# A change to a kernel

A Trainium2 kernel in raw Bass. Each change is traced through the code before it is run; then its result is given, and at the end why.

## The inputs

From the reference program:

~~~python
D_MODEL = 1024
BATCH = 1
SEQ = 2048
DEPTH = 1
CHUNK = 64
MIX_WIDTH = D_MODEL
CONV_WIDTH = MIX_WIDTH // 2
SSM_WIDTH = MIX_WIDTH - CONV_WIDTH
CONV_HEADS = 8
CONV_KERNEL = 31
SSM_GROUP = 16
SSM_GROUPS = SSM_WIDTH // SSM_GROUP
SSM_STATE = 64
DT_MIN = 1e-3
DT_MAX = 1e-1
IN_WIDTH = 2 * CONV_WIDTH + SSM_WIDTH
MOE_GROUPS = 4
EXPERTS_PER_GROUP = 8
N_EXPERTS = MOE_GROUPS * EXPERTS_PER_GROUP
TOP_K = 2
D_EXPERT = D_MODEL // 2
MOE_BLOCK = 128
EPS = 1e-6
kernel_name = "hybrid_conv_s5_hmoe_encoder"
~~~

The reference program's inputs, by name, type and shape:

~~~text
x: float32 [1, 2048, 1024]
g_mix: float32 [1, 1024]
w_in: float32 [1, 1024, 1536]
conv_w: float32 [1, 31, 512]
conv_b: float32 [1, 512]
conv_ln_g: float32 [1, 512]
conv_ln_b: float32 [1, 512]
ssm_lam_re: float32 [1, 32, 64]
ssm_lam_im: float32 [1, 32, 64]
ssm_log_dt: float32 [1, 32]
ssm_b_re: float32 [1, 32, 64, 16]
ssm_b_im: float32 [1, 32, 64, 16]
ssm_c_re: float32 [1, 32, 16, 64]
ssm_c_im: float32 [1, 32, 16, 64]
ssm_d: float32 [1, 512]
ssm_glu_w: float32 [1, 512, 512]
ssm_glu_b: float32 [1, 512]
g_branch: float32 [1, 1024]
w_out: float32 [1, 1024, 1024]
g_ffn: float32 [1, 1024]
w_router_group: float32 [1, 1024, 4]
b_router_group: float32 [1, 4]
w_router_expert: float32 [1, 1024, 32]
b_router_expert: float32 [1, 32]
w_gate: float32 [1, 32, 1024, 512]
w_up: float32 [1, 32, 1024, 512]
w_down: float32 [1, 32, 512, 1024]
g_final: float32 [1024]
~~~

## The kernel

This version passes the check below. Parts that the changes do not touch are left out, as marked.

~~~python
import math
from contextlib import ExitStack
import concourse.bass as bass
from concourse import mybir
FP32 = mybir.dt.float32
FP32R = mybir.dt.float32r
INT32 = mybir.dt.int32
ALU = mybir.AluOpType
ACT = mybir.ActivationFunctionType
AX = mybir.AxisListType
P = 128
EPS = 1e-6
SEQ, D = 2048, 1024
# ... lines 14 to 18 left out
T8 = 8
NK = SEQ // T8
KD = D // P
# ... lines 22 to 30 left out
class Chain:
    def __init__(self, engine, sem, base=0):
        self.engine, self.sem, self.base, self.n = engine, sem, base, 0
    def __call__(self, instruction):
        self.n += 1
        instruction.then_inc(self.sem, 1)
        self.engine.wait_ge(self.sem, self.base + self.n)
# ... lines 38 to 90 left out
def complex_mul(engine, step, outr, outi, ar, ai, br, bi, t, u):
    step(engine.tensor_tensor(t, ar, br, ALU.mult))
    step(engine.tensor_tensor(u, ai, bi, ALU.mult))
    step(engine.tensor_tensor(outr, t, u, ALU.subtract))
    step(engine.tensor_tensor(t, ar, bi, ALU.mult))
    step(engine.tensor_tensor(u, ai, br, ALU.mult))
    step(engine.tensor_tensor(outi, t, u, ALU.add))
def hybrid_encoder(nc, x, g_mix, w_in, conv_w, conv_b, conv_ln_g, conv_ln_b, lam_re, lam_im, log_dt,
# ... lines 99 to 118 left out
    with ExitStack() as ctx:
# ... lines 120 to 137 left out
        with ExitStack() as mixing:
            sb, _, _ = alloc(nc, mixing, "weights")
            weights = dict(wo_hi=sb("wo_hi", [P, KD, D], FP32R), wo_lo=sb("wo_lo", [P, KD, D], FP32R),
                           glu_hi=sb("glu_hi", [P, CT, SW], FP32R), glu_lo=sb("glu_lo", [P, CT, SW], FP32R))
            ssm(nc, scratch, decay8, weights, w_out, glu_w)
            mix(nc, scratch, ident, logits, weights, x, conv_ln_g, conv_ln_b, ssm_d, glu_b, g_branch,
                g_ffn, w_rg, b_rg, w_re, b_re_router)
        with ExitStack() as moe:
            weights = ExpertWeights(nc, moe, w_gate, w_up, w_down)
            route(nc, scratch, ident, logits, counts, weights)
            experts(nc, scratch, ident, counts, weights)
        final_norm(nc, scratch, g_final, out)
def load_column(nc, engine, to, vector):
    with nc.allow_non_contiguous_dma(reason="a short vector, read once"):
        return engine.dma_start(to, vector.rearrange("(c p) -> p c", p=P))
def alloc(nc, ctx, prefix):
    def sb(name, shape, dt=FP32):
        return ctx.enter_context(nc.sbuf_tensor(f"{prefix}_{name}", shape, dt))
    def ps(name, shape=(P, 512)):
        return ctx.enter_context(nc.psum_tensor(f"{prefix}_{name}", list(shape), FP32))
    def sem(name):
        return ctx.enter_context(nc.semaphore(f"{prefix}_{name}"))
    return sb, ps, sem
def semaphores_cleared_after(nc, ctx):
    taken = []
    def give_back():
        nc.all_engine_barrier()
        nc.clear_and_free_semaphores(taken)
        nc.all_engine_barrier()
    ctx.callback(give_back)
    def sem(name):
        taken.append(nc.alloc_semaphore(name=name))
        return taken[-1]
    return sem
def constants(nc, sem, ident, eye_turn):
    with ExitStack() as ctx:
        cleared, built = sem("const_cleared"), sem("const_built")
        block = ctx.enter_context(nc.Block())
        @block.gpsimd
        def _(pool):
            nc.gpsimd.memset(ident[:, :], 0.0).then_inc(cleared, 1)
            nc.gpsimd.memset(eye_turn[:, :], 0.0).then_inc(cleared, 1)
            pool.wait_ge(cleared, 2)
            step = Chain(pool, built)
            def diagonal(ap, base, fill):
                step(nc.gpsimd.affine_select(out=ap, in_=ap, compare_op=ALU.not_equal, fill=fill, base=-base,
                                             pattern=[[-1, ap.shape[1]]], channel_multiplier=1))
            diagonal(ident[:, :], 0, 1.0)
            diagonal(eye_turn[:, 0:P], 0, 1.0)
            diagonal(eye_turn[:, P:2 * P], NS, 1.0)
            diagonal(eye_turn[:, P:2 * P], -NS, -1.0)
def projection(nc, sem, scratch, x, g_mix, w_in, ident, conv_w, lagged, tables_st,
               lam_re, lam_im, log_dt, lam, pw_re, pw_im, decay8):
    RAW = 4
    NZ = 3 * CW
    x_rows = x.rearrange("(h k s) d -> s k h d", s=T8, h=2)
    w_rows = w_in.rearrange("(c p) n -> c p n", p=P)
    with ExitStack() as ctx:
        sb, ps, _ = alloc(nc, ctx, "proj")
        w_raw = sb("w_raw", [P, RAW, NZ])
        w_hi, w_lo = sb("w_hi", [P, KD, NZ], FP32R), sb("w_lo", [P, KD, NZ], FP32R)
        h_hi, h_lo = sb("h_hi", [P, 2, KD, NK], FP32R), sb("h_lo", [P, 2, KD, NK], FP32R)
        x_sb = sb("x_sb", [P, 2, 2, D])
        junk = sb("junk", [P, D])
        gain = sb("gain", [P, KD])
        stat = sb("stat", [P, 4, 2])
        sig = sb("sig", [P, 2, NK])
        s_out, u_out = sb("s_out", [P, CT, NK]), sb("u_out", [P, CT, NK])
        p_tr = [ps("p_tr0"), ps("p_tr1")]
        p_z = [ps(f"p_z{i}") for i in range(6)]
        taps, rev = sb("taps", [TAPS, CW]), sb("rev", [TAPS, TAPS])
        lam_rows, dt = sb("lam_rows", [GRP, 2, P]), sb("dt", [P, GRP])
        small, turn8 = sb("small", [P, 8, GRP]), sb("turn8", [P, 2, GRP])
        turn, tt = sb("turn", [P, 2, UG, NK]), sb("tt", [P, 2, UG, NK // 2])
        cleared, rev_done, params_in, taps_turned, taps_laid = (
            sem(n) for n in ("cleared", "rev_done", "params_in", "taps_turned", "taps_laid"))
        lam_turned, lam_read, base_own, turn8_ready, turns_own, turns_st = (
            sem(n) for n in ("lam_turned", "lam_read", "base_own", "turn8_ready", "turns_own", "turns_st"))
        turns_begun = sem("turns_begun")
        w_read = [sem(f"w_read{i}") for i in range(RAW)]
        w_hi_done, w_lo_done = sem("w_hi_done"), sem("w_lo_done")
        gain_in, x_in = sem("gain_in"), [sem("x_in0"), sem("x_in1")]
        squared, own, scaled = sem("squared"), sem("own"), sem("scaled")
        turned, hi_done, lo_done = sem("turned"), sem("hi_done"), sem("lo_done")
        z_done, z_free_s, sig_done, u_done = sem("z_done"), sem("z_free_s"), sem("sig_done"), sem("u_done")
# ... lines 223 to 234 stand in the diff
            sp.dma_start(x_sb[:, 0], x_rows[0]).then_inc(x_in[0], 16)
            sp.dma_start(taps[:, :], conv_w).then_inc(params_in, 16)
            for i, part in enumerate((lam_re, lam_im)):
                for h in range(2):
                    sp.dma_start(lam_rows[:, i, h * NS:(h + 1) * NS], part).then_inc(params_in, 16)
            sp.dma_start(dt[:, :], log_dt.partition_broadcast(P)).then_inc(params_in, 16)
            for c in range(KD):
                if c >= RAW:
                    sp.wait_ge(w_lo_done, c - RAW + 1)
                sp.dma_start(w_raw[:, c % RAW], w_rows[c]).then_inc(w_read[c % RAW], 16)
            sp.dma_start(x_sb[:, 1], x_rows[1]).then_inc(x_in[1], 16)
            sp.wait_ge(taps_laid, 1)
            for i in range(TB):
                sp.dma_start(scratch["toeplitz"].rearrange("t i g q j -> i (g q) t j")[i],
                             lagged[:, :, TB - 1 - i:3 * TB - 1 - i]).then_inc(tables_st, 16)
            s_v = scratch["s"].rearrange("(c p) s k -> s p c k", p=P)
            u_v = scratch["u"].rearrange("(c p) s k -> s p c k", p=P)
            def body(n, half, more):
                sp.wait_ge(z_free_s, n * 2 + 2)
                sp.dma_start(s_v[n], s_out[:, :, :]).then_inc(s_stored, 16)
                sp.wait_ge(u_done, n * CT + CT)
                sp.dma_start(u_v[n], u_out[:, :, :]).then_inc(u_stored, 16)
            with sp.Fori(0, PAIRS - 1) as i:
                for half in range(2):
                    n = i * 2 + half
                    sp.wait_ge(turned, n * 4 + 4)
                    sp.dma_start(x_sb[:, half], x_rows[n + 2]).then_inc(x_in[half], 16)
                    body(n, half, True)
            for n in (T8 - 2, T8 - 1):
                body(n, n % 2, True)
            sp.wait_ge(s_stored, 16 * T8)
            sp.wait_ge(u_stored, 16 * T8)
        @block.scalar
        def _(act):
            def square(n, half):
                act.wait_ge(x_in[half], (n - half) * 8 + 16)
                for h in range(2):
                    nc.scalar.activation(junk[:, :], x_sb[:, half, h], ACT.Square,
                                         accum_out=stat[:, 0, h:h + 1]).then_inc(squared, 1)
                    act.wait_ge(squared, n * 2 + h + 1)
            def highs(n, half, js):
                for j in js:
                    act.wait_ge(turned, n * 4 + j + 1)
                    for c in (2 * j, 2 * j + 1):
                        last = nc.scalar.activation(h_hi[:, half, c], p_tr[j % 2][:, (c % 2) * NK:(c % 2 + 1) * NK],
                                                    ACT.Copy, scale=gain[:, c:c + 1])
                    last.then_inc(hi_done, 1)
            def copy_ssm(n):
                for j in range(2):
                    act.wait_ge(z_done, n * 6 + j + 1)
                    if j == 0:
                        act.wait_ge(s_stored, n * 16)
                    nc.scalar.copy(s_out[:, 2 * j:2 * j + 2, :].rearrange("p c k -> p (c k)"),
                                   p_z[j][:, :]).then_inc(z_free_s, 1)
            def gates(n, js):
                for j in js:
                    act.wait_ge(z_done, n * 6 + 3 + j)
                    if j >= 2:
                        act.wait_ge(u_done, n * CT + j - 1)
                    nc.scalar.activation(sig[:, j % 2], p_z[2 + j][:, NK:2 * NK], ACT.Sigmoid).then_inc(sig_done, 1)
            act.wait_ge(gain_in, 16)
            square(0, 0)
            for c in range(KD):
                act.wait_ge(w_read[c % RAW], 16 * (c // RAW + 1))
                nc.scalar.copy(w_hi[:, c], w_raw[:, c % RAW]).then_inc(w_hi_done, 1)
                if c == 0:
                    highs(0, 0, range(4))
            def body(n, half, more):
                if more:
                    square(n + 1, 1 - half)
                copy_ssm(n)
                for js in ((0, 1), (2, 3)):
# ... lines 307 to 313 stand in the diff
            G.memset(rev[:, :], 0.0).then_inc(cleared, 1)
            G.memset(lagged[:, :, :], 0.0).then_inc(cleared, 1)
            pool.wait_ge(cleared, 2)
            G.affine_select(out=rev[:, :], in_=rev[:, :], compare_op=ALU.not_equal, fill=1.0,
                            base=-(TAPS - 1), pattern=[[1, TAPS]], channel_multiplier=1).then_inc(rev_done, 1)
            pool.wait_ge(turn8_ready, 1)
            for i, one in enumerate((1.0, 0.0)):
                G.memset(turn[:, i, :, 0:1], one)
            turn_steps = 2 + 6 * int(math.log2(NK))
            with pool.Fori(0, NU) as n:
                step = Chain(pool, turns_own, n * turn_steps)
                pool.wait_ge(turns_st, n * 32)
                pool.sem_inc(turns_begun, 1)
                for i in range(2):
                    t8 = turn8[:, i, :].rearrange("p (u g) -> p u g", g=UG)[:, bass.ds(n, 1)]
                    step(G.tensor_copy(turn[:, i, :, 1:2], t8.rearrange("p u g -> p g u")))
                m = 1
                while m < NK:
                    w = min(m, NK - 1 - m)
                    at_m = [turn[:, i, :, m:m + 1].broadcast_to([P, UG, w]) for i in range(2)]
                    known = [turn[:, i, :, 1:1 + w] for i in range(2)]
                    new = [turn[:, i, :, m + 1:m + 1 + w] for i in range(2)]
                    complex_mul(G, step, *new, *at_m, *known, tt[:, 0, :, 0:w], tt[:, 1, :, 0:w])
                    m *= 2
                assert step.n == turn_steps
                pool.sem_inc(turns_begun, 1)
                for i, name in enumerate(("twc", "tws")):
                    pool.dma_start(scratch[name].rearrange("p (u g) m -> u p g m", g=UG)[n], turn[:, i]).then_inc(turns_st, 16)
            pool.wait_ge(turns_st, 32 * NU)
        @block.vector
        def _(dve):
            V = nc.vector
            def chunk_turn():
                step = Chain(dve, base_own)
                scr = [small[:, i, :] for i in range(8)]
                exp_precise(nc, step, dt[:, :], dt[:, :], scr[0], scr[1], scr[2])
                mag, sn, cs = scr[3], scr[4], scr[5]
                step(V.tensor_tensor(scr[6], lam[:, 0, :], dt[:, :], ALU.mult))
                exp_precise(nc, step, mag, scr[6], scr[0], scr[1], scr[2])
                step(V.tensor_tensor(scr[6], lam[:, 1, :], dt[:, :], ALU.mult))
                sincos_precise(nc, step, sn, cs, scr[6], scr[0], scr[1])
                step(V.tensor_tensor(pw_re[:, 1, :], mag, cs, ALU.mult))
                step(V.tensor_tensor(pw_im[:, 1, :], mag, sn, ALU.mult))
                step(V.tensor_tensor(scr[6], mag, mag, ALU.mult))
                step(V.tensor_tensor(scr[7], scr[6], scr[6], ALU.mult))
                step(V.tensor_tensor(decay8[:, :], scr[7], scr[7], ALU.mult))
                for _ in range(3):
                    step(V.tensor_tensor(scr[0], sn, sn, ALU.mult))
                    step(V.scalar_tensor_tensor(out=sn, in0=sn, scalar=2.0, in1=cs, op0=ALU.mult, op1=ALU.mult))
                    step(V.tensor_scalar(cs, scr[0], -2.0, 1.0, ALU.mult, ALU.add))
                step(V.tensor_tensor(scr[0], sn, sn, ALU.mult))
                step(V.tensor_tensor(scr[1], cs, cs, ALU.mult))
                step(V.tensor_tensor(scr[0], scr[0], scr[1], ALU.add))
                step(V.tensor_scalar(scr[0], scr[0], -0.5, 1.5, ALU.mult, ALU.add))
                step(V.tensor_tensor(turn8[:, 0, :], cs, scr[0], ALU.mult))
                step(V.tensor_tensor(turn8[:, 1, :], sn, scr[0], ALU.mult))
                V.engine_nop().then_inc(turn8_ready, 1)
            def scale_x(n, half):
                step = Chain(dve, own, n * (RSQRT_STEPS + 1))
                dve.wait_ge(squared, n * 2 + 2)
                a = stat[:, 1]
                step(nc.vector.tensor_scalar(a, stat[:, 0], 1.0 / D, EPS, ALU.mult, ALU.add))
                rsqrt(nc, step, stat[:, 3], a, stat[:, 2], stat[:, 0])
                for h in range(2):
                    last = nc.vector.tensor_scalar(x_sb[:, half, h], x_sb[:, half, h], stat[:, 3, h:h + 1], None, ALU.mult)
                last.then_inc(scaled, 1)
            def lows(n, half, js):
                for j in js:
                    dve.wait_ge(hi_done, n * 4 + j + 1)
                    for c in (2 * j, 2 * j + 1):
                        last = nc.vector.scalar_tensor_tensor(
                            out=h_lo[:, half, c], in0=p_tr[j % 2][:, (c % 2) * NK:(c % 2 + 1) * NK],
                            scalar=gain[:, c:c + 1], in1=h_hi[:, half, c].bitcast(FP32),
                            op0=ALU.mult, op1=ALU.subtract)
                    last.then_inc(lo_done, 1)
            def glu(n, js):
                for j in js:
                    dve.wait_ge(sig_done, n * CT + j + 1)
                    if j == 0:
                        dve.wait_ge(u_stored, n * 16)
                    nc.vector.tensor_tensor(u_out[:, j], p_z[2 + j][:, 0:NK], sig[:, j % 2], ALU.mult).then_inc(u_done, 1)
            dve.wait_ge(gain_in, 16)
            scale_x(0, 0)
            dve.wait_ge(lam_turned, 1)
            nc.vector.tensor_copy(lam[:, :, :].rearrange("p i g -> p (i g)"), p_tr[1][:, 0:2 * GRP]).then_inc(lam_read, 1)
            dve.wait_ge(cleared, 2)
            dve.wait_ge(taps_turned, 1)
            nc.vector.tensor_copy(lagged[:, :, TB - 1:TB - 1 + TAPS],
                                  p_z[5][:, 0:P].rearrange("p (t l) -> p t l", t=CT)[:, :, 0:TAPS]).then_inc(taps_laid, 1)
            for c in range(KD):
                dve.wait_ge(w_hi_done, c + 1)
                nc.vector.tensor_tensor(w_lo[:, c], w_raw[:, c % RAW], w_hi[:, c].bitcast(FP32),
# ... lines 406 to 412 stand in the diff
                for js in ((0, 1), (2, 3)):
# ... lines 414 to 420 stand in the diff
                pe.wait_ge(scaled, n + 1)
                for j in js:
                    if j >= 2:
                        pe.wait_ge(lo_done, n * 4 + j - 1)
                    for c in (2 * j, 2 * j + 1):
                        for h in range(2):
                            at = (c % 2) * NK + h * P
                            last = nc.tensor.transpose(p_tr[j % 2][:, at:at + P], x_sb[:, half, h, c * P:(c + 1) * P], ident[:, :])
                    last.then_inc(turned, 1)
            units = [(8, 9), (10, 11), (0, 4), (1, 5), (2, 6), (3, 7)]
            def product(o, m, c, half, start=None, stop=None):
                whi, wlo = w_hi[:, c, m * P:(m + 1) * P], w_lo[:, c, m * P:(m + 1) * P]
                nc.tensor.matmul(o, whi, h_hi[:, half, c], start=c == 0 if start is None else start, stop=False)
                nc.tensor.matmul(o, whi, h_lo[:, half, c], start=False, stop=False)
                return nc.tensor.matmul(o, wlo, h_hi[:, half, c], start=False, stop=c == KD - 1 if stop is None else stop)
            def first_products():
                pe.wait_ge(lo_done, 4)
                for c in range(KD):
                    pe.wait_ge(w_lo_done, c + 1)
                    for j, blocks in enumerate(units):
                        for b, m in enumerate(blocks):
                            last = product(p_z[j][:, b * NK:(b + 1) * NK], m, c, 0,
# ... lines 443 to 449 stand in the diff
                    if j == 0:
                        pe.wait_ge(z_free_s, n * 2)
                        pe.wait_ge(u_done, n * CT)
                    for b, m in enumerate(blocks):
                        o = p_z[j][:, b * NK:(b + 1) * NK]
                        for c in range(KD):
                            last = product(o, m, c, half)
                    last.then_inc(z_done, 1)
                    if more and j in (1, 3):
                        transposes(n + 1, 1 - half, (j - 1, j))
            pe.wait_ge(params_in, 16 * 6)
            for i in range(2):
                last = nc.tensor.transpose(p_tr[1][:, i * GRP:(i + 1) * GRP], lam_rows[:, i, :], ident[0:GRP, 0:GRP])
            last.then_inc(lam_turned, 1)
            pe.wait_ge(rev_done, 1)
            for t in range(CT):
                last = nc.tensor.matmul(p_z[5][:, t * 32:t * 32 + TAPS], taps[:, t * P:(t + 1) * P], rev[:, :],
                                        start=True, stop=True)
            last.then_inc(taps_turned, 1)
            pe.wait_ge(lam_read, 1)
            transposes(0, 0, range(4))
            pe.wait_ge(taps_laid, 1)
            first_products()
            products(1, 1, True)
            with pe.Fori(1, PAIRS - 1) as i:
                products(i * 2, 0, True)
                products(i * 2 + 1, 1, True)
            products(T8 - 2, 0, True)
            products(T8 - 1, 1, False)
def convolution_and_tables(nc, scratch, conv_b, tables_st, ident, eye_turn, lam, pw_re, pw_im,
                           b_re, b_im, c_re, c_im):
    NB = SEQ // TB
    QB = 512 // NB
    BANKS = 32 // QB
    NP = T8 + 1
    FREE_TILES = CT - NU // BANKS
    with ExitStack() as ctx:
        sb, ps, sem = alloc(nc, ctx, "conv")
        toep = sb("toep", [P, 2, 32, 2, P])
        bias = sb("bias", [P, CT])
        u = sb("u", [P, T8, NK])
        ut = sb("ut", [P, 2, 1 + NB, 32])
        o = sb("o", [P, NB, 32])
        yt, y = sb("yt", [P, NK, T8]), sb("y", [P, 2, T8, NK])
        p_o = ps("p_o", (P, BANKS, 512))
        b_in, cleared, cleared_dve, ut_cleared = (sem(n) for n in ("b_in", "cleared", "cleared_dve", "ut_cleared"))
        u_in, toep_in = sem("u_in"), [sem("toep_in0"), sem("toep_in1")]
        turned, product, copied, back, made = (sem(n) for n in ("turned", "product", "copied", "back", "made"))
        stored = [sem("stored0"), sem("stored1")]
        b_raw, bb = sb("b_raw", [P, 2, GRP, GC]), sb("bb", [P, 2, GRP, GC])
        c_rows, c_cols = sb("c_rows", [P, 2, CT, P]), sb("c_cols", [P, 2, GRP * GC])
        tmp = sb("tmp", [P, 2, GRP, GC])
        small, wide = sb("small", [P, 8, GRP]), sb("wide", [P, 2, T8 // 2, GRP])
        in_re, in_im = sb("in_re", [P, GRP, NP]), sb("in_im", [P, GRP, NP])
        out_re, out_im = sb("out_re", [P, GRP, NP]), sb("out_im", [P, GRP, NP])
        v = sb("v", [P, UG, T8, GC])
        o1 = sb("o1", [P, UG, NP, GC])
        vt = sb("vt", [P, UG, NP, GC])
        w12, o2 = sb("w12", [P, UG, 2 * P]), sb("o2", [P, UG, P])
        kern = sb("kern", [GC, UG, LAGS * GC])
        p_w = [ps("p_w0"), ps("p_w1")]
        p_k, p_oo = ps("p_k"), ps("p_oo")
        loaded, own, v_own = sem("loaded"), sem("own"), sem("v_own")
        c_turned, c_ready, factors_ready = sem("c_turned"), sem("c_ready"), sem("factors_ready")
        v_ready, products_done, tab_copied = sem("v_ready"), sem("products_done"), sem("tab_copied")
        kern_clear = sem("kern_clear")
        st_w, st_o1, st_o2, st_k = (sem(n) for n in ("st_w", "st_o1", "st_o2", "st_k"))
        block = ctx.enter_context(nc.Block())
        LOADS = 4 + 4
        @block.gpsimd
        def _(pool):
            for half in range(2):
                nc.gpsimd.memset(toep[:, half, 16:].rearrange("p q h o -> p (q h o)"), 0.0).then_inc(cleared, 1)
            nc.gpsimd.memset(kern[:, :, :], 0.0).then_inc(kern_clear, 1)
        @block.sync
        def _(sp):
            u_v = scratch["u"].rearrange("(t p) s k -> t p s k", p=P)
            sp.dma_start(u[:, :, :], u_v[0]).then_inc(u_in, 16)
            load_column(nc, sp, bias[:, :], conv_b).then_inc(b_in, 16)
            sp.wait_ge(tables_st, 16 * TB)
# ... lines 530 to 550 left out
            with sp.Fori(0, NU) as n:
# ... lines 552 to 561 left out
        def _(dve):
# ... lines 563 to 615 left out
            def units(first, end):
# ... lines 617 to 626 left out
                with dve.Fori(first, end) as n:
# ... lines 628 to 687 left out
        def _(act):
# ... lines 689 to 716 left out
            for t in range(CT):
                with act.Fori(0, BANKS) as i:
# ... lines 719 to 724 left out
def ssm(nc, scratch, decay8, weights, w_out, glu_w):
    SG = GRP // CT
    SLOTS = SG // 2
    with ExitStack() as ctx:
# ... lines 729 to 754 left out
        def over_blocks(engine, body):
            with engine.Fori(0, CT // 2) as i:
# ... lines 757 to 761 left out
        def _(sp):
# ... lines 763 to 781 left out
            def body(i, half, blocks, next_pieces):
                if next_pieces or half == 0:
                    for q in range(PR):
                        sp.wait_ge(wo_lo_done, i * 8 + (4 * half + q + 1))
                        load_piece(i + half, 1 - half, q)
                if next_pieces or half == 0:
                    sp.wait_ge(glu_lo_done, i * 2 + (half + 1))
                    sp.dma_start(glu_raw[:, :], glu_rows[i * 2 + (half + 1)]).then_inc(glu_in, 16)
                if blocks:
                    sp.wait_ge(y_done, (i * 2 + half + 1) * PR)
                    load(i * 2 + half + 2, half)
# ... lines 793 to 797 left out
            with sp.Fori(0, CT // 2 - 1) as i:
# ... lines 799 to 803 left out
        def _(pe):
# ... lines 805 to 816 left out
            def body(n, i, half, more=True):
                for q in range(PR):
                    if q + 1 < PR:
                        drive_of(n, i, half, q + 1)
                    elif more:
                        drive_of(n + 1, i + half, 1 - half, 0)
                    if q == 0:
                        pe.wait_ge(out_loaded[half], (i + 1) * 16 * OUT_LOADS)
                    out_of(n, half, q)
# ... lines 826 to 840 left out
            with pe.Fori(0, CT // 2 - 1) as i:
# ... lines 842 to 885 left out
            def body(n, i, half):
                for q in range(PR):
                    m = n * PR + q
                    bank = q % 2
                    gs = slice(2 * q, 2 * q + 2)
                    pool.wait_ge(scanned, 2 * m + 2)
                    if q >= 2:
                        pool.wait_ge(y_done, m - 1)
                    else:
                        pool.wait_ge(y_done, n * PR)
                    nc.gpsimd.tensor_tensor(e1[:, bank, :, 1:NK + 1], state[:, bank], twc[:, half, gs], ALU.mult).then_inc(e_done, 1)
                    nc.gpsimd.tensor_tensor(e2[:, bank, :, 1:NK + 1], state[:, bank], tws[:, half, gs], ALU.mult).then_inc(e_done, 1)
# ... lines 898 to 901 left out
            def body(n, i, half):
                for q in range(PR):
                    m = n * PR + q
                    if q % 2 == 0:
                        act.wait_ge(y_stored[q // 2], n * T8 * 16)
                    act.wait_ge(y_done, m + 1)
                    nc.scalar.copy(y[:, 2 * q:2 * q + 2, :].rearrange("p g k -> p (g k)"), p_y[q % 2][:, :]).then_inc(y_copied, 1)
                    if q == 0:
                        for k in range(PR):
                            act.wait_ge(wo_in[k], n * 16 + 16)
                            nc.scalar.copy(piece(weights["wo_hi"], i, half, k), wo_raw[:, k]).then_inc(wo_hi_done, 1)
                        act.wait_ge(glu_in, n * 16 + 16)
                        nc.scalar.copy(weights["glu_hi"][:, bass.ds(n, 1)].squeeze(1), glu_raw[:, :]).then_inc(glu_hi_done, 1)
                    if q % 2 == 1:
                        act.wait_ge(y_copied, m + 1)
                        gs = slice(2 * q - 2, 2 * q + 2)
                        for s in range(T8):
                            act.dma_start(y_v[n][s][:, gs], y[s * GC:(s + 1) * GC, gs]).then_inc(y_stored[q // 2], 16)
# ... lines 920 to 922 left out
def wait(engine, sem, value):
    if not isinstance(value, int) or value > 0:
        engine.wait_ge(sem, value)
def mix(nc, scratch, ident, logits, weights, x, ln_g, ln_b, ssm_d, glu_b, g_branch, g_ffn,
# ... lines 927 to 930 left out
    with ExitStack() as ctx:
# ... lines 932 to 936 left out
        wr, br = sb("wr", [P, KD, NL]), sb("br", [P, NL])
# ... lines 938 to 947 left out
        cat_hi, cat_lo = sb("cat_hi", [P, 2, KD, TN], FP32R), sb("cat_lo", [P, 2, KD, TN], FP32R)
        x_sb, x2, h = sb("x_sb", [P, 2, D]), sb("x2", [P, 2, D]), sb("h", [P, 2, D])
        junk, hT = sb("junk", [P, D]), sb("hT", [P, KD, P])
# ... lines 951 to 969 left out
        def over_steps(engine, body):
            body(0, 0)
            body(1, 1)
            with engine.Fori(0, (T8 - 4) // 2) as i:
# ... lines 974 to 1007 left out
            def body(n, par):
                if not last_step(n) and not (isinstance(n, int) and n == T8 - 1):
                    sp.wait_ge(ln_tr, n * 2 + 2)
                    load_front(n + 1)
                    sp.wait_ge(yg_done, n + 1)
                    load_ssm(n + 1)
                if not first(n):
                    for t in range(2):
                        q = n * 2 - 2 + t
                        sp.wait_ge(h_done, q + 1)
                        sp.dma_start(rows("acc")[n - 1][t], x2[:, t]).then_inc(x2_st[t], 16)
                        sp.dma_start(rows("h")[n - 1][t], h[:, t]).then_inc(h_st[t], 16)
                        if not last_step(n):
                            sp.dma_start(x_sb[:, t], x_rows[n][t]).then_inc(x_ld[t], 16)
# ... lines 1022 to 1027 left out
        def _(pool):
            nc.gpsimd.memset(ones[:, :], 1.0).then_inc(ones_done, 1)
            nc.gpsimd.memset(zero[:, :], 0.0).then_inc(zeroed, 1)
            with pool.Fori(0, T8) as n:
# ... lines 1032 to 1081 left out
            def body(n, par):
                if not last_step(n):
                    front1(n)
                if not first(n) and not (isinstance(n, int) and n == 1):
                    logit(n * 2 - 3, 1)
                if not last_step(n):
                    front2(n, par)
                if not first(n):
                    tile_square(n * 2 - 2, 0)
                if not last_step(n):
                    front3(n, par)
                if not first(n):
                    logit(n * 2 - 2, 0)
                    tile_square(n * 2 - 1, 1)
# ... lines 1096 to 1177 left out
            def body(n, par):
                if not last_step(n):
                    front1(n)
                if not first(n):
                    sums(n - 1)
                    out_tile(n * 2 - 2, n - 1, 0)
                    if not (isinstance(n, int) and n == 1):
                        logit(n * 2 - 3, 1)
                if not last_step(n):
                    front2(n, par)
                if not first(n):
                    out_tile(n * 2 - 1, n - 1, 1)
                    logit(n * 2 - 2, 0)
# ... lines 1191 to 1193 left out
        def _(pe):
# ... lines 1195 to 1212 left out
            def glu(n):
                pe.wait_ge(yg_lo_done, n + 1)
                for b, bank in enumerate((pa, pb)):
                    if b == 1:
                        pe.wait_ge(yc_done, n * CT + 2)
                    for m in (2 * b, 2 * b + 1):
                        o = bank[:, (m % 2) * TN:(m % 2 + 1) * TN]
                        for c in range(CT):
                            ms = slice(m * P, (m + 1) * P)
                            nc.tensor.matmul(o, glu_hi[:, c, ms], yg_hi[:, c], start=c == 0, stop=False)
                            nc.tensor.matmul(o, glu_hi[:, c, ms], yg_lo[:, c], start=False, stop=False)
                            last = nc.tensor.matmul(o, glu_lo[:, c, ms], yg_hi[:, c], start=False, stop=c == CT - 1)
                    last.then_inc(glu_done, 1)
# ... lines 1226 to 1249 left out
            def logit(q, t, sums_n):
# ... lines 1251 to 1258 left out
                for c in range(KD):
                    last = nc.tensor.matmul(pd[:, 64:64 + NL], hT[:, c], wr[:, c], start=c == 0, stop=c == KD - 1)
# ... lines 1261 to 1263 left out
            def body(n, par):
                if not last_step(n):
                    ln_in(n)
                if not first(n):
                    sums(n - 1)
                    out_tile(n * 2 - 2, n - 1, 0, 1 - par)
                    if not (isinstance(n, int) and n == 1):
                        if not last_step(n):
                            pe.wait_ge(yn_done, n + 1)
                        logit(n * 2 - 3, 1, n)
                if not last_step(n):
                    ln_out(n)
                    glu(n)
                if not first(n):
                    out_tile(n * 2 - 1, n - 1, 1, 1 - par)
                    if not last_step(n):
                        pe.wait_ge(yc_done, n * CT + CT)
                        pe.wait_ge(glu_sig, n * 2 + 1)
                    logit(n * 2 - 2, 0, n)
            over_steps(pe, body)
            logit(2 * T8 - 1, 1, T8)
class ExpertWeights:
# ... lines 1286 to 1297 left out
    def load(self, engine, e, u):
        for h in range(self.HALVES):
            piece = slice(4 * h, 4 * h + 4)
            source = self.views[u][e][:, piece] if u < 2 else self.views[u][e][:, h]
            engine.dma_start(self.raw[u][:, piece], source).then_inc(self.raw_in[u], 16)
# ... lines 1303 to 1307 left out
    def split_lo(self, engine, tensor_tensor, e, u):
        for h in range(self.HALVES):
            piece = slice(4 * h, 4 * h + 4)
            engine.wait_ge(self.hi_done[u], e * self.HALVES + h + 1)
# ... lines 1312 to 1317 left out
        before, ones = sb("before", [P, P]), sb("ones", [P, P])
# ... lines 1319 to 1464 left out
def experts(nc, scratch, ident, counts, weights):
    HALVES = weights.HALVES
    hi, lo, w_lo = weights.hi, weights.lo, weights.lo_done
    with ExitStack() as ctx:
# ... lines 1469 to 1471 left out
        xh, xl = sb("xh", [P, KD, P], FP32R), sb("xl", [P, KD, P], FP32R)
# ... lines 1473 to 1484 left out
        def over_blocks(engine, body, before=None, flags=False):
            with engine.Fori(0, NE) as e:
                n = engine.value_load(counts[0:1, 0, bass.ds(e, 1)], min_val=1, max_val=SEQ // P)
                start = engine.value_load(counts[0:1, 1, bass.ds(e, 1)], min_val=0, max_val=NBLK)
                last = engine.value_load(counts[0:1, 2, bass.ds(e, 1)], min_val=1, max_val=3 * NBLK) if flags else None
                with engine.Fori(0, n) as j:
                    body(start + j, e, j, last)
        @block.sync
        def _(sp):
            with sp.Fori(1, NE - 1) as e:
# ... lines 1495 to 1514 left out
            def body(b, e, j, last):
                pool.wait_ge(x_in, b * 16 + 32)
                pool.sem_inc(gathers, 1)
                load_ids(b + 2)
                pool.wait_ge(scattered, b * 16 + 16)
                pool.sem_inc(scatters, 1)
                pool.dma_start(ids_s[:, :], table[b]).then_inc(ids_s_in, 16)
                pool.wait_ge(x_turned, b * 2 + 4)
                gather(b + 2)
                pool.wait_ge(ids_s_in, b * 16 + 16)
                pool.wait_ge(y_done, b * 2 + 2)
                pool.sem_inc(scatters, 1)
                nc.gpsimd.indirect_dma_start(out=scratch["acc"][:, :],
                                             out_offset=bass.IndirectOffsetOnAxis(ap=ids_s[:, 0:1], axis=0),
                                             in_=y[:, :], in_offset=None, compute_op=ALU.add).then_inc(scattered, 16)
# ... lines 1530 to 1541 left out
            def body(b, e, j, last):
                act.wait_ge(gate_done, b + 1)
                nc.scalar.activation(sil[:, :], p_gate[:, :], ACT.Silu).then_inc(sil_done, 1)
                with act.If(j == last - 1):
                    weights.split_hi(act, e + 1, 0)
                with act.Else():
                    pass
                act.wait_ge(hid_turned, b + 1)
                nc.scalar.copy(hh[:, :, :].rearrange("p c t -> p (c t)"), p_hid[:, :]).then_inc(hid_hi, 1)
                turn_x(b + 1)
                with act.If(j == last - 1):
                    weights.split_hi(act, e + 1, 1)
                with act.Else():
                    pass
                act.wait_ge(ids_s_in, b * 16 + 16)
                for i in range(2):
                    act.wait_ge(down_done, b * 2 + i + 1)
                    nc.scalar.activation(y[:, i * 512:(i + 1) * 512], p_y[i][:, :], ACT.Copy,
                                         scale=ids_s[:, 1:2].bitcast(FP32)).then_inc(y_done, 1)
                with act.If(j == last - 1):
                    weights.split_hi(act, e + 1, 2)
                with act.Else():
                    pass
# ... lines 1565 to 1574 left out
            def body(b, e, j, last):
                dve.wait_ge(sil_done, b + 1)
                dve.wait_ge(up_done, b + 1)
                V.tensor_tensor(hid[:, :], p_up[:, :], sil[:, :], ALU.mult).then_inc(hid_done, 1)
                dve.wait_ge(hid_hi, b + 1)
                V.tensor_tensor(hl[:, :, :].rearrange("p c t -> p (c t)"), p_hid[:, :],
                                hh[:, :, :].rearrange("p c t -> p (c t)").bitcast(FP32), ALU.subtract).then_inc(hid_lo, 1)
                turn_x(b + 1)
                with dve.If(j == last - 1):
                    for u in range(3):
                        weights.split_lo(dve, V.tensor_tensor, e + 1, u)
                with dve.Else():
                    pass
            over_blocks(dve, body, flags=True)
        @block.tensor
        def _(pe):
# ... lines 1591 to 1601 left out
            def body(b, e, j, last):
                pe.wait_ge(x_lo, b * 2 + 2)
                for u, bank, done in ((0, p_gate, gate_done), (1, p_up, up_done)):
                    if u == 0:
                        wait(pe, hid_done, b)
                    for c in range(KD):
                        if c % 4 == 0:
                            pe.wait_ge(w_lo[u], e * HALVES + c // 4 + 1)
                        last_mm = product(bank, e, u, xh[:, c], xl[:, c], c, c, c == KD - 1)
# ... lines 1611 to 1625 left out
def final_norm(nc, scratch, g_final, out):
    with ExitStack() as ctx:
# ... lines 1628 to 1638 left out
        def over_groups(engine, body):
            with engine.Fori(0, NI // 2) as j:
# ... lines 1641 to 1643 left out
        def _(sp):
# ... lines 1645 to 1656 left out
            with sp.Fori(0, NI // 2 - 1) as j:
# ... lines 1658 to 1665 left out
            def body(n, j, half):
                act.wait_ge(scales_read, n + 1)
                for i in range(NB):
                    act.wait_ge(x_in[half][i], j * 16 + 16)
                    nc.scalar.activation(junk[:, :], x[:, half, i], ACT.Square, accum_out=st[:, 0, i:i + 1]).then_inc(squared, 1)
                    act.wait_ge(squared, n * NB + (i + 1))
# ... lines 1672 to 1674 left out
            def body(n, j, half):
                step = Chain(dve, own, n * (1 + RSQRT_STEPS))
                dve.wait_ge(squared, n * NB + NB)
                step(nc.vector.tensor_scalar(st[:, 1], st[:, 0], 1.0 / D, EPS, ALU.mult, ALU.add))
                dve.sem_inc(scales_read, 1)
                rsqrt(nc, step, scale[:, :], st[:, 1], st[:, 2], st[:, 3])
                wait(dve, stored[half], j * (16 * NB))
                for i in range(NB):
                    nc.vector.scalar_tensor_tensor(out=o[:, half, i], in0=x[:, half, i], scalar=scale[:, i:i + 1],
                                                   in1=gain[:, :], op0=ALU.mult, op1=ALU.mult).then_inc(made, 1)
# ... lines 1685 to 1707 left out
~~~

## The check

Each version is built for the chip and then run in the instruction-level simulator with its race detector on. The run must end, and the outputs must be finite and agree with the reference within bounds. A version can fail by a data race, a semaphore race, a deadlock, NaN or inf, wrong values, a read of memory that it has not written, or a refusal by the build. The simulator fills memory that was never written with NaN and refuses most reads of bytes that still belong to an earlier tile.

## Change 1, to the kernel above

~~~diff
--- before.py
+++ after.py
@@ -223,12 +223,6 @@
         s_stored, u_stored = sem("s_stored"), sem("u_stored")
         block = ctx.enter_context(nc.Block())
         PAIRS = T8 // 2
-        def over_tiles(engine, body):
-            with engine.Fori(0, PAIRS - 1) as i:
-                body(i * 2, 0, True)
-                body(i * 2 + 1, 1, True)
-            body(T8 - 2, 0, True)
-            body(T8 - 1, 1, False)
         @block.sync
         def _(sp):
             load_column(nc, sp, gain[:, :], g_mix).then_inc(gain_in, 16)
@@ -307,7 +301,16 @@
                     if more:
                         highs(n + 1, 1 - half, js)
                     gates(n, js)
-            over_tiles(act, body)
+            square(1, 1)
+            highs(1, 1, range(4))
+            copy_ssm(0)
+            gates(0, range(4))
+            body(1, 1, True)
+            with act.Fori(1, PAIRS - 1) as i:
+                body(i * 2, 0, True)
+                body(i * 2 + 1, 1, True)
+            body(T8 - 2, 0, True)
+            body(T8 - 1, 1, False)
         @block.gpsimd
         def _(pool):
             G = nc.gpsimd
@@ -406,7 +409,6 @@
                                         ALU.subtract).then_inc(w_lo_done, 1)
                 if c == 0:
                     lows(0, 0, range(4))
-            chunk_turn()
             def body(n, half, more):
                 if more:
                     scale_x(n + 1, 1 - half)
@@ -414,7 +416,16 @@
                     if more:
                         lows(n + 1, 1 - half, js)
                     glu(n, js)
-            over_tiles(dve, body)
+            scale_x(1, 1)
+            lows(1, 1, range(4))
+            glu(0, range(4))
+            chunk_turn()
+            body(1, 1, True)
+            with dve.Fori(1, PAIRS - 1) as i:
+                body(i * 2, 0, True)
+                body(i * 2 + 1, 1, True)
+            body(T8 - 2, 0, True)
+            body(T8 - 1, 1, False)
         @block.tensor
         def _(pe):
             def transposes(n, half, js):
@@ -443,7 +454,8 @@
                                            start=c == 0 and b == 0, stop=c == KD - 1 and b == 1)
                         if c == KD - 1:
                             last.then_inc(z_done, 1)
-                transposes(1, 1, range(4))
+                    if c >= KD - 3 and c < KD - 1:
+                        transposes(1, 1, range(2 * (c - KD + 3), 2 * (c - KD + 3) + 2))
             def products(n, half, more):
                 pe.wait_ge(lo_done, n * 4 + 4)
                 for j, blocks in enumerate(units):
~~~

### Trace

1. The diff, in order.
   - Hunk 1 removes `over_tiles`.
   - Hunk 2 (ScalarE) replaces `over_tiles(act, body)` with a hand-written tile 0 (`square(1, 1)`, `highs(1, 1, range(4))`, `copy_ssm(0)`, `gates(0, range(4))`), `body(1, 1, True)`, a loop from i=1, and tiles 6 and 7. It touches squared, turned, hi_done, z_done, z_free_s, sig_done, u_done; stat, h_hi, s_out, sig.
   - Hunk 3 (VectorE) removes the early `chunk_turn()`.
   - Hunk 4 (VectorE) puts `scale_x(1, 1)`, `lows(1, 1, range(4))`, `glu(0, range(4))`, then `chunk_turn()`, then the same tile sequence.
   - Hunk 5 (TensorE) moves `transposes(1, 1, ...)` into the c loop of `first_products`, two j at a time. It touches p_tr, turned, and the waits on scaled and lo_done.

2. Name check for hunk 1. `over_tiles` was called only by the scalar and vector blocks; both calls are replaced. The sync and tensor blocks have their own loops. No line of `projection` is unprinted: 406 to 412, 414 to 420 and 443 to 449 are all in the diff. The name closes.

3. Tile coverage. PAIRS = 4, so `Fori(1, 3)` gives i = 1, 2, hence n = 2, 3, 4, 5. With tile 0 by hand, body(1), body(6) and body(7), each n occurs once. TensorE has `first_products`, `products(1)`, i = 1, 2, then 6 and 7: the same. Halves are n % 2 throughout.

4. Trips of the new condition, KD = 8. `c >= 5 and c < 7`: c=5 gives `range(0, 2)`, c=6 gives `range(2, 4)`. So j = 0, 1, 2, 3 each occur once, and turned goes from 4 to 8. The `if` stands at the level of the `for j` loop, so it runs after all six units of that c. `last` inside `transposes` is local, so the z_done increments at c=7 keep their matmuls.

5. Can TensorE hang at c=5? It needs `pe.wait_ge(scaled, 2)`. That comes from `scale_x(1, 1)`, now after all eight w_lo subtractions, and it waits squared >= 4. ScalarE supplies squared 3 and 4 from `square(1, 1)`, after all eight w_hi copies, with `x_in[1]` >= 16. SP issues that load after the weight loads, which wait only on w_lo_done up to 4. The weight path needs TensorE only for `transposes(0, 0, range(4))` and the taps, both issued before `first_products`. No edge returns to c=5, so scaled reaches 2.

6. Can it hang at c=6? For j=2 the wait is lo_done >= 4+2-1 = 5, for j=3 it is 6. `highs(1, 1)` j=0 needs turned >= 5, issued at the end of c=5; it gives hi_done 5, and `lows` then gives lo_done 5. j=1 likewise gives 6. ScalarE and VectorE both have their four-j loops here with no z_done wait before them. Had `copy_ssm(0)` stood before `highs`, its z_done wait could only be met at c=7, closing a cycle; the new order puts `highs` first. At j=2, 3 they need turned 7 and 8, issued before c=7. The cycle does not exist.

7. After c=7. z_done reaches 6. `copy_ssm(0)` waits 1 and 2, then `gates(0)` waits 3, 4, 5, 6. For j=2 gates waits u_done >= 1; `glu(0)` j=0 supplies it once sig_done is 1. For j=3 it waits u_done 2, from glu j=1. This alternation ends with sig_done 4 and u_done 4.

8. Does the transpose traffic disturb the open sums? p_z occupies six banks and p_tr two others. The Trainium skill's PSUM page says a `first_mm` clears bits only in its own bank and quadrants. The transposes write p_tr, so partial sums in p_z keep their bits.

9. Bank clashes in p_tr. At c=5, j=0 and j=1 overwrite banks last read by `lows(0, 0)` j=2 and 3; `pe.wait_ge(lo_done, 4)` at the top of `first_products` closes this. At c=6, lo_done 5 and 6 release each bank after VectorE has read it, and VectorE read only after hi_done. One engine at a time holds each bank.

10. Operand writes: h_hi and h_lo half 1 are written while products read half 0. They are disjoint, and `products(1, 1, True)` waits lo_done >= 8. x_sb half 1 is read by the transposes after scaled 2, which follows both VectorE scalings. SP reloads half 1 only after turned >= 8. TensorE page: matmuls complete in program order, so 8 covers all transposes.

11. Is `stat` safe? `square(2, 0)` overwrites `stat[:, 0]`, which `rsqrt` of tile 1 uses. ScalarE reaches it after `highs(1, 1)` has waited turned 5, which follows scaled 2. For tile 1 over tile 0, `highs(0, 0)` waits on turned, which needs scaled 1. Both are ordered. The `own` bases run 0, then RSQRT_STEPS + 1, in tile order, so Chain counts agree.

12. Is h_hi half 0 overwritten too soon by `highs(2, 0)`? It waits turned >= 9, from `transposes(2, 0, (0, 1))`, issued after all of `first_products`. Completion order closes it.

13. `chunk_turn` moved later. Its inputs: dt was loaded under params_in, which TensorE waits at 96 before lam_turned, and VectorE waits lam_turned. lam reaches VectorE through lam_read, TensorE's transposes, hi_done, and the waits in `lows`. small and turn8 have no other VectorE use. Pool waits `turn8_ready`; nothing VectorE waits on comes from the turns. base_own is a separate semaphore from `own`, starting at 0. Who is delayed: `products(1)` after units 0 and 1 waits scaled 3, which now follows `chunk_turn`. That is delay only, since `chunk_turn` waits on VectorE alone. Pool still ends on `turns_st, 32 * NU`.

14. Literal zeros: `copy_ssm(0)` issues `act.wait_ge(s_stored, 0)` and `glu(0)` issues `dve.wait_ge(u_stored, 0)`, where a register stood before. Could the build refuse them? The helper `wait` elsewhere skips zeros, which raises the question. The Bass memcpy example calls `gpsimd.wait_ge(dma_sem, i*32)` with a Python i = 0, so an immediate zero wait is ordinary use. It is met at once and orders nothing, which is right because s_out and u_out have no earlier store.

15. Tile 1 seam. `products(1)` waits z_free_s 2 and u_done 4 before any p_z bank is rewritten; both follow the last reads of all six banks. `gates(1)` j=0 rewrites `sig[:, 0]` after z_done 9, which follows u_done 4, so the read by glu(0) j=2 is done. `copy_ssm(1)` waits s_stored 16, `glu(1)` waits u_stored 16; SP issues both after z_free_s 2 and u_done 4. `square(2, 0)` waits x_in[0] >= 32, loaded by SP after turned 4.

16. Middle and last trips. At n=4 the waits are lo_done 20, z_free_s 8, u_done 16, with the loop bodies unchanged. At n=7 `more` is False on all three engines, so no tile 8 is requested. Counts end at z_done 48 and u_done 32.

17. Weighing. No cycle, unordered access or illegal operand was found. The riskiest new accesses are the transposes into p_tr inside the open product loop; `highs(1, 1, range(4))` and `lows(1, 1, range(4))` placed before any z_done or sig_done wait keep them live, and lo_done 4, 5, 6 keep them ordered. The residual doubt is the builder's treatment of the zero waits. The forecast is a pass.

Verdict before the run: it passes the check (chance of passing: 92 in 100).

### Result

The version passed the check.

## Why change 1 passed

A near version deadlocked:

~~~text
DeadlockException: Deadlock detected!
simulate(): machine quiescent with 46 timeline(s) still parked — deadlock:
  core 0 I-1587: parked on SemWait { wait: SyncWait { sync_type: semaphore, id: 129, ant_name: Some("lo_done"), wait_mode: sem_ge_imm, wait_value: Some(5), wait_reg: None }, receive_overhead_ns: 29 }
  core 0 I-1606: parked on DeviceAc
~~~

From that version to this one:

~~~diff
--- before.py
+++ after.py
@@ -224,10 +224,4 @@
         block = ctx.enter_context(nc.Block())
         PAIRS = T8 // 2
-        def over_tiles(engine, body):
-            with engine.Fori(0, PAIRS - 1) as i:
-                body(i * 2, 0, True)
-                body(i * 2 + 1, 1, True)
-            body(T8 - 2, 0, True)
-            body(T8 - 1, 1, False)
         @block.sync
         def _(sp):
@@ -308,5 +302,14 @@
                         highs(n + 1, 1 - half, js)
                     gates(n, js)
-            over_tiles(act, body)
+            square(1, 1)
+            highs(1, 1, range(4))
+            copy_ssm(0)
+            gates(0, range(4))
+            body(1, 1, True)
+            with act.Fori(1, PAIRS - 1) as i:
+                body(i * 2, 0, True)
+                body(i * 2 + 1, 1, True)
+            body(T8 - 2, 0, True)
+            body(T8 - 1, 1, False)
         @block.gpsimd
         def _(pool):
@@ -414,5 +417,7 @@
                         lows(n + 1, 1 - half, js)
                     glu(n, js)
-            body(0, 0, True)
+            scale_x(1, 1)
+            lows(1, 1, range(4))
+            glu(0, range(4))
             chunk_turn()
             body(1, 1, True)
~~~

Moving tile 1's transposes inside `first_products` makes TensorE depend on ScalarE's `highs` of tile 1 before any `z_done` exists. At c=6, `transposes` for j=2 executes `pe.wait_ge(lo_done, n * 4 + j - 1)`, value 5. The fifth increment comes from `lows(1, 1, ...)` j=0, which waits `hi_done` 5 from `highs`. `z_done` first rises only at c=7.

The passing version puts `highs(1, 1, range(4))` before `copy_ssm(0)`, so `highs` needs only `turned` 5 to 8, all supplied by c=5 and c=6.

In the near version `over_tiles(act, body)` begins with `body(i * 2, 0, True)` at i = 0: `square`, then `copy_ssm(n)`, whose first wait is `z_done` 1, then `highs`. TensorE waits for `lo_done` 5, VectorE for `hi_done` 5, ScalarE for `z_done` 1. The message prints exactly `lo_done` with value 5. In the printed code only that j=2 wait asks for it, so I-1587 is very likely TensorE's; the rest of the chain is read from the code.

VectorE's old body already ran `lows` for j=0 and 1 before `glu`, which gives `lo_done` 6, all that c=6 asks for. By the code the ScalarE reorder is therefore what breaks the cycle; that reorder alone was not run.

The deciding rule is the code's: each engine meets its own waits in program order.

On a chip. No chip run of this version is shown, and a pass in the simulator leaves that open.

The trace in hindsight. The forecast was right. Step 6 decided it, and named the very cycle that the near version met: `copy_ssm(0)` before `highs`.

Step 5 is false where it says the weight path needs TensorE "only for `transposes(0, 0, range(4))` and the taps": VectorE also executes `dve.wait_ge(lam_turned, 1)` before the `w_lo` loop, and TensorE supplies it from the `lam_rows` transposes. Those too precede `first_products`, so the conclusion stands. Step 13 is also wrong to say that `scaled` 3 "now follows `chunk_turn`": in the old code `chunk_turn()` stood before `over_tiles(dve, body)`, so `scaled` 3 followed it there too. What the move puts later is `turn8_ready`, which only Pool waits on.

The open doubt over `wait_ge` with value 0 (steps 14 and 17) is settled for this build and simulator by the pass. Step 13 did not have the bodies of `exp_precise` and `sincos_precise`, which are left out.

To carry over. When work is moved ahead of the point where an accumulation signals completion, follow each engine's program order for the producers it now waits on, and check that none of them first waits for that completion signal.
